# FFN phase: second-operand subtractions and residual adds moved from GpSimd to the Vector engine, with the down-projection schedule and the last normalisation rearranged

A Trainium2 kernel in raw Bass, reviewed for correctness before it was run.

## The reference

~~~python
import math
import jax, jax.numpy as jnp
from jax import lax
import numpy as np
D_MODEL = 1024
BATCH = 1
SEQ = 2048
DEPTH = 1
CHUNK = 64
HEAD_DIM = 64
ROPE_THETA = 10000.0
EPS = 1e-6
NEG = -1e30
MIX_W = D_MODEL
SWA_WIDTH = MIX_W // 2
SWA_Q_HEADS = SWA_WIDTH // HEAD_DIM
SWA_KV_HEADS = 2
SWA_GROUP = SWA_Q_HEADS // SWA_KV_HEADS
SWA_WINDOW = 128
SWA_WIN_CHUNKS = SWA_WINDOW // CHUNK
DIFF_WIDTH = MIX_W - SWA_WIDTH
DIFF_V_DIM = 2 * HEAD_DIM
DIFF_HEADS = DIFF_WIDTH // DIFF_V_DIM
Q_BLOCK = 128
D_FF = -(-8 * D_MODEL // (3 * 256)) * 256
IN_WIDTHS = [SWA_Q_HEADS * HEAD_DIM, SWA_KV_HEADS * HEAD_DIM, SWA_KV_HEADS * HEAD_DIM,
             DIFF_HEADS * 2 * HEAD_DIM, DIFF_HEADS * 2 * HEAD_DIM, DIFF_HEADS * DIFF_V_DIM]
IN_W = sum(IN_WIDTHS)
IN_SPLITS = [int(v) for v in np.cumsum(IN_WIDTHS)[:-1]]
kernel_name = "hybrid_swa_sink_diff_attn_block"
def rms_norm(x, g):
    xf = x.astype(jnp.float32)
    y = xf * lax.rsqrt(jnp.mean(xf * xf, axis=-1, keepdims=True) + EPS)
    return (y * g.astype(jnp.float32)).astype(x.dtype)
def rope_tables(seq):
    inv = 1.0 / (ROPE_THETA ** (jnp.arange(0, HEAD_DIM, 2, dtype=jnp.float32) / HEAD_DIM))
    pos = jnp.arange(seq, dtype=jnp.float32)
    ang = pos[:, None] * inv[None, :]
    return jnp.cos(ang), jnp.sin(ang)
def apply_rope(t, cos, sin):
    x1, x2 = jnp.split(t.astype(jnp.float32), 2, axis=-1)
    c = cos[None, :, None, :]
    s = sin[None, :, None, :]
    return jnp.concatenate([x1 * c - x2 * s, x2 * c + x1 * s], axis=-1).astype(t.dtype)
def swa_sink_attention(q, k, v, sinks):
    b, s, hq, d = q.shape
    nc = s // CHUNK
    qb = q.reshape(b, nc, CHUNK, SWA_KV_HEADS, SWA_GROUP, d)
    def band(t):
        tc = t.reshape(b, nc, CHUNK, SWA_KV_HEADS, d)
        pad = jnp.pad(tc, ((0, 0), (SWA_WIN_CHUNKS - 1, 0), (0, 0), (0, 0), (0, 0)))
        return jnp.concatenate([pad[:, i:i + nc] for i in range(SWA_WIN_CHUNKS)], axis=2)
    kb, vb = band(k), band(v)
    scores = jnp.einsum('bncugd,bnmud->bnugcm', qb, kb).astype(jnp.float32) * (HEAD_DIM ** -0.5)
    slot_chunk = jnp.arange(SWA_WIN_CHUNKS * CHUNK) // CHUNK
    key_chunk = jnp.arange(nc)[:, None] - (SWA_WIN_CHUNKS - 1) + slot_chunk[None, :]
    valid = key_chunk >= 0
    scores = jnp.where(valid[None, :, None, None, None, :], scores, NEG)
    sink = sinks.astype(jnp.float32).reshape(SWA_KV_HEADS, SWA_GROUP)[None, None, :, :, None, None]
    sink = jnp.broadcast_to(sink, scores.shape[:-1] + (1,))
    p = jax.nn.softmax(jnp.concatenate([scores, sink], axis=-1), axis=-1)[..., :-1]
    out = jnp.einsum('bnugcm,bnmud->bncugd', p.astype(v.dtype), vb)
    return out.reshape(b, s, hq * d)
def diff_attention(q, k, v, lam, subln_g, lambda_init):
    b, s, h2, d = q.shape
    h = h2 // 2
    nqb = s // Q_BLOCK
    qb = q.reshape(b, nqb, Q_BLOCK, h2, d).transpose(1, 0, 3, 2, 4)
    kt = k.transpose(0, 2, 1, 3)
    vt = v.transpose(0, 2, 1, 3)
    key_chunk = jnp.arange(s) // CHUNK
    def block(args):
        qi, idx = args
        q_chunk = (idx * Q_BLOCK + jnp.arange(Q_BLOCK)) // CHUNK
        sc = jnp.einsum('bhqd,bhkd->bhqk', qi, kt).astype(jnp.float32) * (HEAD_DIM ** -0.5)
        mask = key_chunk[None, :] <= q_chunk[:, None]
        sc = jnp.where(mask[None, None], sc, NEG)
        p = jax.nn.softmax(sc, axis=-1).reshape(b, h, 2, Q_BLOCK, s)
        a = p[:, :, 0] - lam * p[:, :, 1]
        return jnp.einsum('bhqk,bhkv->bhqv', a.astype(vt.dtype), vt)
    o = lax.map(block, (qb, jnp.arange(nqb)))
    o = o.transpose(1, 0, 3, 2, 4).reshape(b, s, h, DIFF_V_DIM)
    o = rms_norm(o, subln_g) * (1.0 - lambda_init)
    return o.reshape(b, s, h * DIFF_V_DIM)
def setup_inputs(seed: int = 0) -> dict:
    key = jax.random.key(seed)
    ks = jax.random.split(key, 16)
    nrm = lambda k, shape, scale: jax.random.normal(k, shape, dtype=jnp.float32) * scale
    gain = lambda k, shape: 1.0 + 0.02 * jax.random.normal(k, shape, dtype=jnp.float32)
    return {
        "x": nrm(ks[0], (BATCH, SEQ, D_MODEL), 1.0),
        "w_in": nrm(ks[1], (DEPTH, D_MODEL, IN_W), D_MODEL ** -0.5),
        "swa_sinks": nrm(ks[2], (DEPTH, SWA_Q_HEADS), 1.0),
        "diff_lambda_q1": nrm(ks[3], (DEPTH, HEAD_DIM), 0.1),
        "diff_lambda_k1": nrm(ks[4], (DEPTH, HEAD_DIM), 0.1),
        "diff_lambda_q2": nrm(ks[5], (DEPTH, HEAD_DIM), 0.1),
        "diff_lambda_k2": nrm(ks[6], (DEPTH, HEAD_DIM), 0.1),
        "diff_subln": gain(ks[7], (DEPTH, DIFF_V_DIM)),
        "w_out": nrm(ks[8], (DEPTH, MIX_W, D_MODEL), MIX_W ** -0.5),
        "norm_mix_pre": gain(ks[9], (DEPTH, D_MODEL)),
        "norm_mix_post": gain(ks[10], (DEPTH, D_MODEL)),
        "norm_ffn_pre": gain(ks[11], (DEPTH, D_MODEL)),
        "norm_ffn_post": gain(ks[12], (DEPTH, D_MODEL)),
        "w_gate": nrm(ks[13], (DEPTH, D_MODEL, D_FF), D_MODEL ** -0.5),
        "w_up": nrm(ks[14], (DEPTH, D_MODEL, D_FF), D_MODEL ** -0.5),
        "w_down": nrm(ks[15], (DEPTH, D_FF, D_MODEL), D_FF ** -0.5),
    }
def reference(x, w_in, swa_sinks, diff_lambda_q1, diff_lambda_k1, diff_lambda_q2, diff_lambda_k2,
              diff_subln, w_out, norm_mix_pre, norm_mix_post, norm_ffn_pre, norm_ffn_post,
              w_gate, w_up, w_down):
    b, s, _ = x.shape
    cos, sin = rope_tables(s)
    for l in range(DEPTH):
        lambda_init = 0.8 - 0.6 * math.exp(-0.3 * l)
        h = rms_norm(x, norm_mix_pre[l])
        proj = h @ w_in[l]
        qa, ka, va, qd, kd, vd = jnp.split(proj, IN_SPLITS, axis=-1)
        qa = apply_rope(qa.reshape(b, s, SWA_Q_HEADS, HEAD_DIM), cos, sin)
        ka = apply_rope(ka.reshape(b, s, SWA_KV_HEADS, HEAD_DIM), cos, sin)
        va = va.reshape(b, s, SWA_KV_HEADS, HEAD_DIM)
        out_a = swa_sink_attention(qa, ka, va, swa_sinks[l])
        qd = apply_rope(qd.reshape(b, s, 2 * DIFF_HEADS, HEAD_DIM), cos, sin)
        kd = apply_rope(kd.reshape(b, s, 2 * DIFF_HEADS, HEAD_DIM), cos, sin)
        vd = vd.reshape(b, s, DIFF_HEADS, DIFF_V_DIM)
        lam = (jnp.exp(jnp.sum(diff_lambda_q1[l].astype(jnp.float32) * diff_lambda_k1[l].astype(jnp.float32)))
               - jnp.exp(jnp.sum(diff_lambda_q2[l].astype(jnp.float32) * diff_lambda_k2[l].astype(jnp.float32)))
               + lambda_init)
        out_b = diff_attention(qd, kd, vd, lam, diff_subln[l], lambda_init)
        mixed = jnp.concatenate([out_a, out_b], axis=-1) @ w_out[l]
        x = x + rms_norm(mixed, norm_mix_post[l])
        h = rms_norm(x, norm_ffn_pre[l])
        f = (jax.nn.silu(h @ w_gate[l]) * (h @ w_up[l])) @ w_down[l]
        x = x + rms_norm(f, norm_ffn_post[l])
    return x
_drawn_inputs = setup_inputs
def setup_inputs(seed=0):
    import zlib
    import numpy as np
    out = dict(_drawn_inputs(seed))
    spreads = {}
    factors = {'swa_sinks': 8.0,
     'diff_lambda_q2': 8.0,
     'diff_subln': 3.296,
     'norm_mix_post': 3.53,
     'norm_ffn_pre': 3.402,
     'norm_ffn_post': 5.009}
    for name, (base, spread) in spreads.items():
        noise = np.random.default_rng([zlib.crc32(name.encode()), seed]).standard_normal(out[name].shape)
        drawn = base * np.exp(spread * noise) if base else spread * noise
        out[name] = __import__('jax').numpy.asarray(drawn.astype(out[name].dtype))
    for name, factor in factors.items():
        out[name] = (out[name] * factor).astype(out[name].dtype)
    return out
~~~

## The kernel before

This version passed the check below.

Parts that the change does not touch are left out, as marked.

~~~python
from contextlib import ExitStack
import numpy as np
import concourse.bass as bass
from concourse import mybir
F32 = mybir.dt.float32
F32R = mybir.dt.float32r
BF16 = mybir.dt.bfloat16
ALU = mybir.AluOpType
ACT = mybir.ActivationFunctionType
AX = mybir.AxisListType
P = 128
S = 2048
D = 1024
TILES = S // P
KC = D // P
HD = 64
EPS = 1e-6
NEG = -1e30
SCALE = HD ** -0.5
QA = 512
KV = 128
WA = QA + 2 * KV
SH = QA // HD
SG = KV // HD
DW = 512
DH = 4
WB = 3 * DW
VD = 2 * HD
LAMBDA_INIT = 0.8 - 0.6
DF = 2816
FC = DF // P
HT = 512
FFN_BASE = 16896
AREA = 16384
# ... lines 35 to 73 left out
class Memory:
# ... lines 75 to 77 left out
    def sb(self, name, shape, dt=F32):
# ... lines 79 to 82 left out
        return self.ctx.enter_context(self.nc.sbuf_tensor(f"{self.phase}_{name}", shape, dt, align_bytes=align))
    def psum(self):
        return self.ctx.enter_context(self.nc.psum_tensor(f"{self.phase}_psum", [P, 8, 512], F32))
    def sem(self, name):
        self.semaphores.append(self.nc.alloc_semaphore(name=f"{self.phase}_{name}"))
# ... lines 88 to 105 left out
def proj_phase(nc, x, w_in, g_pre, sinks, rope, swa_t, q_s, k_s, v_s):
    PASS = 2 * TILES
    WV, WQ, WK = WA + 2 * DW, WA, WA + DW
    RAW = 8
# ... lines 110 to 112 left out
    FIRST = {"q": 0, "kv": KC, "v": 2 * KC, "dk": 3 * KC, "dq": 4 * KC}
# ... lines 114 to 125 left out
    BANK = {("s", 0): 0, ("s", 1): 1, ("s", 2): 2, ("s", 3): 3, ("a", 2): 0, ("a", 3): 1, ("x", 0): 2, ("x", 1): 3,
# ... lines 127 to 129 left out
    with ExitStack() as ctx:
# ... lines 131 to 195 left out
        D_SLOT = {"q": 0, "k": 1}
        D_HL = {"q": dq_hl, "k": dk_hl}
# ... lines 198 to 770 left out
S_SLOTS, T_SLOTS, A_SLOTS, Q_SLOTS = 5, 2, 4, 4
KINDS = {
# ... lines 773 to 787 left out
COMBINED_BY = ("A", "B", "A", "B")
COPIED_BY = ("H", "G", "H", "G")
# ... lines 790 to 857 left out
def diff_attn(nc, q_s, k_s, v_s, lambdas, mixed):
# ... lines 859 to 863 left out
    S_BANKS, T_BANKS, O_BANK = range(S_SLOTS), range(S_SLOTS, S_SLOTS + T_SLOTS), S_SLOTS + T_SLOTS
# ... lines 865 to 869 left out
    with ExitStack() as ctx:
# ... lines 871 to 929 left out
        with nc.Block() as block:
            @block.sync
            def _(sp):
                met = (lam_loaded, 64)
                STORE_LAG = 3
# ... lines 935 to 1049 left out
            def _(dve):
# ... lines 1051 to 1059 left out
                def perform(h, what, s, *rest):
# ... lines 1061 to 1092 left out
                    elif what == "B":
# ... lines 1094 to 1097 left out
                        dve.scalar_tensor_tensor(probs[:, q, 0, cols], probs[:, q, 1, cols], factor[:, r:r + 1],
                                                 probs[:, q, 0, cols], ALU.mult, ALU.add).then_inc(combined, 1)
                    elif what == "G":
                        c, = rest
# ... lines 1102 to 1159 left out
def out_proj(nc, x, swa_t, mixed, w_out, subln, g_post, g_ffn, x_mid, hop_s, hops):
# ... lines 1161 to 1173 left out
    SC = QA // P
    HW = D // 2
    RAW = 6
    pieces = [(c, slice(n * HW, (n + 1) * HW)) for n in range(2) for c in range(KC)]
    with ExitStack() as ctx:
# ... lines 1179 to 1220 left out
        with nc.Block() as block:
            @block.sync
            def _(sp):
# ... lines 1224 to 1229 left out
                def store_tile(sp, k, i):
                    p = k % 2
                    at = steady(lambda t: t * P, k, i)
                    wait_apart(sp, (consts_loaded, 16), (x_added, steady(lambda t: t + 1, k, i)))
                    sp.dma_start(x_mid[bass.ds(at, P), :], x_new[:, p, :]).then_inc(x_stored[p], 16)
                    if k % 2 == 1:
# ... lines 1236 to 1244 left out
                for n, (c, cols) in enumerate(pieces):
# ... lines 1246 to 1248 left out
                    if n == KC - 1:
                        sp.dma_start(post_row[:, :], g_post.unsqueeze(0).broadcast_to([P, D])).then_inc(rows_loaded, 16)
                        sp.dma_start(ffn_row[:, :], g_ffn.unsqueeze(0).broadcast_to([P, D])).then_inc(rows_loaded, 16)
                for n in range(2):
                    sp.dma_start(xb[:, n, :], x[n * P:(n + 1) * P, :]).then_inc(x_loaded[n], 16)
                for k, i in tiles(sp):
                    p = k % 2
# ... lines 1256 to 1258 left out
                    if k >= 1:
                        store_tile(sp, k - 1, i)
                        if k + 1 < TILES:
                            at = steady(lambda t: (t + 1) * P, k, i)
                            sp.dma_start(xb[:, 1 - p, :], x[bass.ds(at, P), :]).then_inc(x_loaded[1 - p], 16)
                    if k == 10:
                        for s in h_stored:
# ... lines 1266 to 1274 left out
            def _(pool):
# ... lines 1276 to 1283 left out
                def y_rstd_of(k, i):
                    q = k % 2
                    pool.wait_ge(y_squared, steady(lambda t: 2 * t + 2, k, i))
                    if k >= 2:
                        pool.wait_ge(y_normed, steady(lambda t: 2 * t - 2, k, i))
                    pool.tensor_tensor(y_rstd[:, q:q + 1], y_ss[:, q, 0:1], y_ss[:, q, 1:2], ALU.add).then_inc(pool_step, 1)
                    wait_apart(pool, (consts_made, 3), (pool_step, steady(lambda t: 3 * t + 1, k, i)))
                    pool_rstd(pool, y_rstd[:, q:q + 1], y_rstd[:, q:q + 1], D, half[:, :], pool_step,
                              steady(lambda t: 3 * t + 2, k, i)).then_inc(y_rstd_ready, 1)
                def add_x(k, i):
                    q = k % 2
                    pool.wait_ge(x_loaded[q], steady(lambda t: 16 * (t // 2 + 1), k, i))
                    if k >= 2:
                        pool.wait_ge(x_stored[q], steady(lambda t: 16 * (t // 2), k, i))
                        pool.wait_ge(h_ready, steady(lambda t: t - 1, k, i))
                    pool.wait_ge(y_normed, steady(lambda t: 2 * t + 2, k, i))
                    pool.tensor_tensor(x_new[:, q, :], y_norm[:, q, :], xb[:, q, :], ALU.add).then_inc(x_added, 1)
                def x_rstd_of(k, i):
                    q = k % 2
# ... lines 1303 to 1330 left out
            def _(act):
# ... lines 1332 to 1348 left out
                def square_x(k, i):
                    q = k % 2
                    act.wait_ge(x_added, steady(lambda t: t + 1, k, i))
                    if k >= 1:
                        act.wait_ge(x_rstd_ready, steady(lambda t: t, k, i))
                    act.activation(x_junk[:, :], x_new[:, q, :], ACT.Square, accum_out=x_ss[:, q:q + 1]).then_inc(x_squared, 1)
                def copy_h(k, i):
                    q = k // 2 % 2
                    for n in range(2):
# ... lines 1358 to 1361 left out
                        act.activation(ht[:, q, to, :, :], ps[:, t_banks.bank("h", k, n), :].rearrange("p (c n) -> p c n", n=P),
                                       ACT.Copy).then_inc(h_copied, 1)
                def hop_half(n, e):
                    act.wait_ge(hop_loaded[n], 16)
                    act.activation(hops[n][:, 0, 2 * e:2 * e + 2, :], hops[n][:, 1, 2 * e:2 * e + 2, :].bitcast(F32), ACT.Copy)\
# ... lines 1367 to 1388 left out
            def _(dve):
# ... lines 1390 to 1394 left out
                def norm_y(k, i):
                    q = k % 2
                    dve.wait_ge(y_rstd_ready, steady(lambda t: t + 1, k, i))
                    if k >= 2:
                        dve.wait_ge(x_added, steady(lambda t: t - 1, k, i))
                    for n in range(2):
                        at = slice(n * HW, (n + 1) * HW)
                        dve.scalar_tensor_tensor(y_norm[:, q, at], ps[:, y_banks.bank("y", k, n), :], y_rstd[:, q:q + 1],
                                                 post_row[:, at], ALU.mult, ALU.mult).then_inc(y_normed, 1)
                def norm_x(k, i):
                    q = k % 2
# ... lines 1406 to 1408 left out
                    dve.scalar_tensor_tensor(h_row[:, :], x_new[:, q, :], x_rstd[:, q:q + 1], ffn_row[:, :],
                                             ALU.mult, ALU.mult).then_inc(h_ready, 1)
                def t_of(k):
                    q = k // 2 % 2
# ... lines 1413 to 1416 left out
                    dve.tensor_tensor(ht[:, q, T2, :, :], ht[:, q, B22, :, :], ht[:, q, T1, :, :], ALU.subtract).then_inc(t_made, 1)
                def hop_half(n, e):
                    dve.wait_ge(hop_hi, 2 * n + e + 1)
                    at = hops[n][:, 1, 2 * e:2 * e + 2, :]
                    dve.tensor_tensor(at, at.bitcast(F32), hops[n][:, 0, 2 * e:2 * e + 2, :].bitcast(F32), ALU.subtract)\
                        .then_inc(hop_split, 1)
                dve.wait_ge(consts_loaded, 16)
                dve.tensor_scalar(sub_col[:, :], sub_col[:, :], 1.0 - LAMBDA_INIT, None, ALU.mult).then_inc(sub_scaled, 1)
                dve.wait_ge(sub_scaled, 1)
                lo_m(0, None)
                for n, (c, cols) in enumerate(pieces):
                    dve.wait_ge(w_hi_done, n + 1)
                    dve.scalar_tensor_tensor(w_lo[:, c, cols], w_raw[:, n % RAW, :], 1.0 if c < SC else sub_col[:, 0:1],
                                             w_hi[:, c, cols].bitcast(F32), ALU.mult, ALU.subtract).then_inc(w_lo_done, 1)
                dve.wait_ge(rows_loaded, 32)
                for k, i in tiles(dve):
# ... lines 1433 to 1523 left out
def ffn(nc, hop_s, hops, x_mid, g_s, y_s, w_gate, w_up, w_down, g_post, out):
    PAIRS = 2
    NJ = FC // 2
    UP = 14 * NJ
    DOWN = 7 * NJ
    UNITS = UP + 2 * DOWN
    USED = UP + DOWN - 7
    R = 7
    X_READ, W_READ = 5, 3
    AGAIN = (2, 3, 4, 5)
# ... lines 1534 to 1541 left out
    with ExitStack() as ctx:
# ... lines 1543 to 1551 left out
        hop_hi = [m.sem(f"hop_hi{n}") for n in range(7)]
        hop_split = [m.sem(f"hop_split{n}") for n in range(7)]
        step_loaded = [m.sem(f"step_loaded{n}") for n in range(8)]
        s_made, w_hi_done, w_split, used = m.sem("s_made"), m.sem("w_hi_done"), m.sem("w_split"), m.sem("used")
        copied, added, silu_done, gated = m.sem("copied"), m.sem("added"), m.sem("silu_done"), m.sem("gated")
        go_made = m.sem("go_made")
        go_stored = [m.sem(f"go_stored{n}") for n in range(7)]
        b_made, y_done, y_copied, y_added = m.sem("b_made"), m.sem("y_done"), m.sem("y_copied"), m.sem("y_added")
        squared, pool_step, rstd_ready = m.sem("squared"), m.sem("pool_step"), m.sem("rstd_ready")
        y_normed, x_loaded, x_added, dve_x_added = (m.sem(n) for n in ("y_normed", "x_loaded", "x_added", "dve_x_added"))
        last_x_loaded = m.sem("last_x_loaded")
        y_stored, y_loaded, stored, last_stored = (m.sem(n) for n in ("y_stored", "y_loaded", "stored", "last_stored"))
        def product_done(p, g):
            return used, USED * p + g + 1
        def step_done(p, t):
            i, c = divmod(t, NJ)
            if c == NJ - 1:
                return y_done, 4 * (7 * p + i + 1)
            return used, USED * p + UP + t - i + 1
        def unit_done(n):
            p, g = divmod(n, UNITS)
            return product_done(p, g) if g < UP else step_done(p, (g - UP) // 2)
        def step_at(p, t):
            r = ring_at[t]
            return step_loaded[r], 32 * (p * ring_uses[r] + ring_turn[t] + 1)
        def step_split(p, t):
            return w_split, UNITS * p + UP + 2 * t + 2
        def unit_source(n):
# ... lines 1580 to 1605 left out
        with nc.Block() as block:
            @block.sync
            def _(sp):
# ... lines 1609 to 1616 left out
                def load_a(p, t):
                    i, c = divmod(t, NJ)
                    r = ring_at[t]
                    sp.wait_ge(go_stored[i], 16 * (NJ * p + c + 1))
                    sp.dma_start(ring[:, 2 * r, :], g_s[p, i, c, :, :]).then_inc(step_loaded[r], 16)
                def load_b(p, t):
                    i, c = divmod(t, NJ)
                    r = ring_at[t]
                    half_of, e = ((0, 0), (1, 0), (1, 1), (0, 0), (0, 1), (1, 1), (0, 1))[i]
                    to = keep[:, c, :] if i == 0 else ring[:, 2 * r + 1, :]
                    sp.dma_start(to, w_down[half_of, c, :, e * HT:(e + 1) * HT]).then_inc(step_loaded[r], 16)
                def load_step(p, t):
                    if ring_before(t) is not None:
                        sp.wait_ge(*step_split(p, ring_before(t)))
                    load_a(p, t)
                    load_b(p, t)
                def up(p):
                    for j in range(NJ):
                        n = NJ * p + j
                        split = UNITS * p + 14 * j
                        if p == 1 and j == 0:
                            sp.wait_ge(y_added, 16)
                            for k in range(4):
                                sp.dma_start(y_s[k, :, :], y1[:, k, :]).then_inc(y_stored, 16)
                        if j + 2 < NJ:
                            for v in range(2):
# ... lines 1643 to 1668 left out
                            load_step(p, 9)
                        store_go(p, j, S1, go_made, 4 * n + 1)
                        store_go(p, j, C11, gated, 4 * n + 4)
                        store_go(p, j, C12, go_made, 4 * n + 2)
                        store_go(p, j, S2, go_made, 4 * n + 3)
                        store_go(p, j, S4, go_made, 4 * n + 4)
                def load_x(tile, p, h, semaphore):
                    for k in range(4):
                        sp.dma_start(tile[:, k, :], x_mid[row(p, h, k):row(p, h, k) + P, :]).then_inc(semaphore, 16)
                def store_rows(tile, p, h, group):
                    for k in range(4):
                        sp.wait_ge(x_added, 4 * group + k + 1)
                        sp.dma_start(out[row(p, h, k):row(p, h, k) + P, :], tile[:, k, :]).then_inc(stored, 16)
                def down(p):
                    for t in range(10, DOWN - 1):
                        load_step(p, t)
                        if p == 0 and t == 22:
                            sp.wait_ge(*product_done(0, UP - 1))
                            load_hop(1, 2)
                            load_hop(1, 3)
                        if p == 1 and t == 12:
                            sp.wait_ge(*product_done(1, UP - 1))
                            for k in range(4):
                                sp.dma_start(b.y_back[:, k, :], y_s[k, :, :]).then_inc(y_loaded, 16)
                            load_x(b.x_back, 0, 0, x_loaded)
                        if p == 1 and t == 38:
                            store_rows(b.y_back, 0, 0, 1)
                            load_x(b.x_back, 1, 0, last_x_loaded)
                        if t == 60:
                            load_x(b.x_in, p, 1, x_loaded)
                        if p == 0 and t == 68:
                            sp.wait_ge(*step_split(0, 5 * NJ - 1))
                            load_hop(1, 0)
                            load_hop(1, 1)
                    if p == 0:
                        sp.wait_ge(*step_split(0, DOWN - 6))
                        for u in range(2):
                            for v in range(2):
                                load_raw(1, 0, v, u)
                    store_rows(y2, p, 1, 2 * p)
                    load_step(p, DOWN - 1)
                    if p == 0:
                        load_hop(1, 4)
                        sp.wait_ge(stored, 64)
                        load_hop(1, 5)
                        sp.wait_ge(*step_split(0, DOWN - 1))
                        for u in range(2):
                            for v in range(2):
                                load_raw(1, 1, v, u)
                for u in range(2):
                    for v in range(2):
# ... lines 1720 to 1723 left out
                    for v in range(2):
                        load_raw(0, 1, v, u)
                for i in (5, 6):
                    load_hop(0, i)
                sp.dma_start(post_row[:, :], g_post.unsqueeze(0).broadcast_to([P, D])).then_inc(post_loaded, 16)
                for p in range(PAIRS):
                    up(p)
                    down(p)
                for k in range(4):
                    sp.wait_ge(*((x_added, 12 + k // 2 + 1) if k % 2 == 0 else (dve_x_added, k // 2 + 1)))
                    sp.dma_start(out[row(1, 0, k):row(1, 0, k) + P, :], y1[:, k, :]).then_inc(last_stored, 16)
                sp.wait_ge(stored, 3 * 64)
                sp.wait_ge(last_stored, 64)
            @block.gpsimd
            def _(pool):
                pool.memset(half[:, :], -0.5).then_inc(consts_made, 1)
                pool.wait_ge(consts_made, 1)
                def a_of(p, j):
                    n = NJ * p + j
                    pool.wait_ge(gated, 4 * n + 3)
                    pool.wait_ge(go_stored[S1], 16 * n)
                    pool.tensor_tensor(go[:, S1, :], go[:, C12, :], go[:, C22, :], ALU.add).then_inc(go_made, 1)
                    pool.wait_ge(gated, 4 * n + 4)
                    pool.wait_ge(go_made, 4 * n + 1)
                    pool.tensor_tensor(go[:, C12, :], go[:, C11, :], go[:, C12, :], ALU.subtract).then_inc(go_made, 1)
                    pool.wait_ge(go_stored[S2], 16 * n)
                    pool.tensor_tensor(go[:, S2, :], go[:, S1, :], go[:, C11, :], ALU.subtract).then_inc(go_made, 1)
                    pool.wait_ge(go_made, 4 * n + 3)
                    pool.wait_ge(go_stored[S4], 16 * n)
                    pool.tensor_tensor(go[:, S4, :], go[:, C21, :], go[:, S2, :], ALU.subtract).then_inc(go_made, 1)
                def b_of(p, t):
                    i, c = divmod(t, NJ)
                    raw = ring[:, 2 * ring_at[t] + 1, :]
                    pool.wait_ge(*step_at(p, t))
                    if i in (1, 2):
                        pool.wait_ge(*step_split(p, t - NJ))
                        pool.tensor_tensor(keep[:, c, :], raw, keep[:, c, :], ALU.subtract).then_inc(b_made, 1)
                    elif i == 3:
                        pool.wait_ge(b_made, 4 * NJ * p + t - 2 * NJ + 1)
                        pool.tensor_tensor(raw, keep[:, c, :], raw, ALU.subtract).then_inc(b_made, 1)
                    else:
                        pool.wait_ge(*step_split(p, t - 2 * NJ))
                        pool.wait_ge(b_made, 4 * NJ * p + t - 2 * NJ + 1)
                        pool.tensor_tensor(keep[:, c, :], raw, keep[:, c, :], ALU.subtract).then_inc(b_made, 1)
                def rstd_of(group):
                    pool.wait_ge(squared, 4 * group + 4)
                    if group:
                        pool.wait_ge(y_normed, 4 * group)
                    pool_rstd(pool, rstd[:, :], ss[:, 0, :], D, half[:, :], pool_step, group + 1).then_inc(rstd_ready, 1)
                def add_x(y, x, group, k):
                    pool.wait_ge(*((x_loaded, 64 * group + 64) if group < 3 else (last_x_loaded, 64)))
                    pool.wait_ge(y_normed, 4 * group + k + 1)
                    pool.tensor_tensor(y[:, k, :], y[:, k, :], x[:, k, :], ALU.add).then_inc(x_added, 1)
                for p in range(PAIRS):
                    for j in range(NJ):
                        a_of(p, j)
                    for t in range(NJ, 5 * NJ):
                        b_of(p, t)
                        if p == 1 and t == 27:
                            rstd_of(1)
                        if p == 1 and 28 <= t < 32:
                            add_x(b.y_back, b.x_back, 1, t - 28)
                    rstd_of(2 * p)
                    for k in range(4):
                        add_x(y2, b.x_in, 2 * p, k)
                pool.wait_ge(y_normed, 12)
                for k in range(4):
                    pool.wait_ge(squared, 12 + 4 + k + 1)
                    pool.tensor_tensor(ss[:, 0, k:k + 1], ss[:, 0, k:k + 1], ss[:, 1, k:k + 1], ALU.add).then_inc(pool_step, 1)
                    pool.wait_ge(pool_step, 3 + 2 * k + 1)
                    pool_rstd(pool, rstd[:, k:k + 1], ss[:, 0, k:k + 1], D, half[:, 0:1], pool_step, 3 + 2 * k + 2)\
                        .then_inc(rstd_ready, 1)
                for k in (0, 2):
                    add_x(y1, b.x_back, 3, k)
            @block.scalar
            def _(act):
                done = [0]
                def hi_until(n):
                    while done[0] <= min(n, PAIRS * UNITS - 1):
                        n_ = done[0]
                        source, ready = unit_source(n_)
                        act.wait_ge(*ready)
                        if n_ >= R:
                            act.wait_ge(*unit_done(n_ - R))
                        act.activation(a_hi[:, n_ % R, :], source, ACT.Copy).then_inc(w_hi_done, 1)
                        done[0] += 1
                def hop_half(p, i, e):
                    act.wait_ge(hop_loaded[i], 16 * (p + (i >= 2)))
                    act.activation(hop[i][:, 0, 2 * e:2 * e + 2, :], hop[i][:, 1, 2 * e:2 * e + 2, :].bitcast(F32), ACT.Copy)\
# ... lines 1813 to 1815 left out
                def up_slot(p, j, q):
# ... lines 1817 to 1848 left out
                    if q == 14:
                        act.wait_ge(added, 6 * n + 5)
                        act.activation(s[:, 0, :], s[:, 0, :], ACT.Silu).then_inc(silu_done, 1)
                def square(y, group, k):
                    if k == 0 and group:
                        act.wait_ge(rstd_ready, group)
                    act.wait_ge(squared, 4 * group + k)
                    act.activation(b.junk[:, :], y[:, k, :], ACT.Square, accum_out=ss[:, 0, k:k + 1]).then_inc(squared, 1)
                def down_step(p, t):
                    i, c = divmod(t, NJ)
                    if t == 0:
                        up_slot(p, NJ - 1, 14)
                    hi_until(UNITS * p + UP + 2 * t + 6)
                    if c == NJ - 1 and i in (0, 2, 3):
                        for k in range(4):
                            act.wait_ge(y_done, 4 * (7 * p + i) + k + 1)
                            to = {0: y1[:, k, 0:HT], 2: y1[:, k, HT:D], 3: y2[:, k, HT:D]}[i]
                            act.activation(to, ps[:, 4 + k, :], ACT.Copy).then_inc(y_copied, 1)
                    if p == 0 and 24 <= t < 28:
                        hop_half(1, 2 + (t - 24) // 2, t % 2)
                    if p == 1 and 14 <= t < 18:
                        act.wait_ge(y_loaded, 64)
                        square(b.y_back, 1, t - 14)
                    if 57 <= t < 61:
                        act.wait_ge(y_added, 16 * p + 4 + t - 57 + 1)
                        square(y2, 2 * p, t - 57)
                    if p == 0 and 67 <= t < 71:
                        hop_half(1, (t - 67) // 2, (t - 67) % 2)
                    if p == 1 and 69 <= t < 73:
                        k = t - 69
                        act.wait_ge(y_added, 16 + 8 + k + 1)
                        if k == 0:
                            act.wait_ge(rstd_ready, 3)
                        act.wait_ge(squared, 12 + k)
                        act.activation(b.junk[:, 0:HT], y1[:, k, HT:D], ACT.Square, accum_out=ss[:, 0, k:k + 1]).then_inc(squared, 1)
                hi_until(5)
                for p in range(PAIRS):
# ... lines 1886 to 1899 left out
                for k in range(4):
                    act.wait_ge(y_added, 16 + 12 + k + 1)
                    act.wait_ge(squared, 16 + k)
                    act.activation(b.junk[:, 0:HT], y1[:, k, 0:HT], ACT.Square, accum_out=ss[:, 1, k:k + 1]).then_inc(squared, 1)
            @block.vector
            def _(dve):
                done = [0]
                def lo_until(n):
                    while done[0] <= min(n, PAIRS * UNITS - 1):
                        n_ = done[0]
                        dve.wait_ge(w_hi_done, n_ + 1)
                        dve.tensor_tensor(a_lo[:, n_ % R, :], unit_source(n_)[0], a_hi[:, n_ % R, :].bitcast(F32), ALU.subtract)\
                            .then_inc(w_split, 1)
                        done[0] += 1
                def hop_half(p, i, e):
                    dve.wait_ge(hop_hi[i], 2 * (p + (i >= 2) - 1) + e + 1)
                    at = hop[i][:, 1, 2 * e:2 * e + 2, :]
                    dve.tensor_tensor(at, at.bitcast(F32), hop[i][:, 0, 2 * e:2 * e + 2, :].bitcast(F32), ALU.subtract)\
                        .then_inc(hop_split[i], 1)
                def s_of(p, j, x, v):
                    n = 8 * (NJ * p + j)
                    turn = 16 * (p * len(range(j % 2, NJ, 2)) + j // 2 + 1)
                    a, c = w_raw[:, j % 2, v, 0, :], w_raw[:, j % 2, v, 1, :]
                    first, second = slice(0, HT), slice(HT, D)
                    split = UNITS * p + 14 * j
                    if x == 1:
                        dve.wait_ge(raw_loaded[j % 2][v][1], turn)
                        if j > 0:
                            dve.wait_ge(w_split, split - 14 + 10 + v + 1)
# ... lines 1929 to 1937 left out
                    if x == 4:
                        dve.wait_ge(w_split, split + 2 + v + 1)
                        dve.wait_ge(s_made, n + 4 + v + 1)
                        dve.tensor_tensor(s1[:, v, :], a[:, second], a[:, first], ALU.subtract).then_inc(s_made, 1)
                def add_bank(to, bank):
                    return dve.tensor_tensor(to, ps[:, bank, :], to, ALU.add)
                def up_slot(p, j, q):
                    n = NJ * p + j
                    x, w = 4 * (j % 2), 4 * (j % 2) + 1
                    if q == 7:
                        dve.wait_ge(copied, 6 * n + 5)
                        add_bank(s[:, 3, :], w).then_inc(added, 1)
                    if q == 8:
                        dve.wait_ge(copied, 6 * n + 6)
                        add_bank(go[:, C22, :], w + 2).then_inc(added, 1)
                    if q == 9:
                        dve.wait_ge(silu_done, 4 * n + 1)
                        dve.wait_ge(added, 6 * n + 2)
                        dve.tensor_tensor(go[:, C22, :], go[:, C22, :], s[:, 3, :], ALU.mult).then_inc(gated, 1)
                    if q == 10:
                        dve.wait_ge(*product_done(p, 14 * j + 9))
                        dve.wait_ge(silu_done, 4 * n + 2)
                        dve.wait_ge(go_made, 4 * n)
                        dve.wait_ge(go_stored[C21], 16 * n)
                        dve.tensor_tensor(go[:, C21, :], ps[:, x + 2, :], s[:, 2, :], ALU.mult).then_inc(gated, 1)
                    if q == 11:
                        dve.wait_ge(*product_done(p, 14 * j + 10))
                        add_bank(s[:, 1, :], w).then_inc(added, 1)
                    if q == 12:
                        dve.wait_ge(*product_done(p, 14 * j + 11))
                        add_bank(go[:, C12, :], w + 2).then_inc(added, 1)
                    if q == 13:
                        dve.wait_ge(silu_done, 4 * n + 3)
                        dve.wait_ge(added, 6 * n + 4)
                        dve.tensor_tensor(go[:, C12, :], go[:, C12, :], s[:, 1, :], ALU.mult).then_inc(gated, 1)
                        dve.wait_ge(*product_done(p, 14 * j + 12))
                        add_bank(s[:, 0, :], x).then_inc(added, 1)
                    if q == 14:
                        dve.wait_ge(*product_done(p, 14 * j + 13))
                        add_bank(go[:, C11, :], x + 2).then_inc(added, 1)
                    if q == 15:
                        dve.wait_ge(silu_done, 4 * n + 4)
                        dve.wait_ge(added, 6 * n + 6)
                        dve.tensor_tensor(go[:, C11, :], go[:, C11, :], s[:, 0, :], ALU.mult).then_inc(gated, 1)
                def norm(y, group, k):
                    if group == 0 and k == 0:
                        dve.wait_ge(post_loaded, 16)
                    dve.wait_ge(rstd_ready, group + 1 if group < 3 else 3 + k + 1)
                    dve.scalar_tensor_tensor(y[:, k, :], y[:, k, :], rstd[:, k:k + 1], post_row[:, :], ALU.mult, ALU.mult)\
                        .then_inc(y_normed, 1)
                def add_c11(p, k):
                    dve.wait_ge(y_done, 4 * (7 * p + 6) + k + 1)
                    add_bank(y1[:, k, 0:HT], 4 + k).then_inc(y_added, 1)
                def down_step(p, t):
                    if t in (0, 1):
                        up_slot(p, NJ - 1, 14 + t)
                    if t in (4 * NJ, 4 * NJ + 1):
                        for k in range(2 * (t - 4 * NJ), 2 * (t - 4 * NJ) + 2):
                            dve.wait_ge(y_copied, 12 * p + 8 + k + 1)
                            add_bank(y2[:, k, HT:D], k).then_inc(y_added, 1)
                    if t in (5 * NJ, 5 * NJ + 1):
                        for k in range(2 * (t - 5 * NJ), 2 * (t - 5 * NJ) + 2):
                            dve.wait_ge(y_done, 4 * (7 * p + 4) + k + 1)
                            dve.tensor_copy(y2[:, k, 0:HT], ps[:, 4 + k, :]).then_inc(y_added, 1)
                    if t in (6 * NJ, 6 * NJ + 1):
                        for k in range(2 * (t - 6 * NJ), 2 * (t - 6 * NJ) + 2):
                            dve.wait_ge(y_done, 4 * (7 * p + 5) + k + 1)
                            add_bank(y1[:, k, HT:D], k).then_inc(y_added, 1)
                    if p == 0 and t == DOWN - 1:
                        s_of(1, 0, 2, 0)
                        s_of(1, 0, 2, 1)
                    lo_until(UNITS * p + UP + 2 * t + 5)
                    if p == 0 and t in (DOWN - 3, DOWN - 2):
                        for v in range(2):
                            s_of(1, 0, 1 if t == DOWN - 3 else 3, v)
                    if p == 0 and 24 <= t < 28:
                        hop_half(1, 2 + (t - 24) // 2, t % 2)
                    if p == 1 and 19 <= t < 23:
                        norm(b.y_back, 1, t - 19)
                    if 62 <= t < 66:
                        norm(y2, 2 * p, t - 62)
                    if p == 0 and 67 <= t < 71:
                        hop_half(1, (t - 67) // 2, (t - 67) % 2)
                lo_until(1)
                for v in range(2):
                    s_of(0, 0, 1, v)
                lo_until(3)
                for x in (3, 2, 4):
                    for v in range(2):
                        s_of(0, 0, x, v)
                for p in range(PAIRS):
                    for g in range(UP):
# ... lines 2030 to 2047 left out
                        if p == 0 and 2 <= g < 12:
                            hop_half(0, g // 2 + 1, g % 2)
                        if p == 1 and g in (2, 3, 5, 6, 9, 10):
                            i, e = ((4, 0), (4, 1), (5, 0), (5, 1), (6, 0), (6, 1))[(2, 3, 5, 6, 9, 10).index(g)]
                            hop_half(1, i, e)
                    for t in range(DOWN):
                        down_step(p, t)
                for k in range(4):
                    add_c11(1, k)
                for k in range(4):
                    norm(y1, 3, k)
                    if k % 2 == 1:
                        dve.wait_ge(last_x_loaded, 64)
                        dve.wait_ge(y_normed, 12 + k + 1)
                        dve.tensor_tensor(y1[:, k, :], y1[:, k, :], b.x_back[:, k, :], ALU.add).then_inc(dve_x_added, 1)
            @block.tensor
            def _(pe):
                def multiply_up(p, j, q):
                    i, v = divmod(q, 2)
                    n, unit = NJ * p + j, UNITS * p + 14 * j + q
                    x = 4 * (j % 2) + 2 * v
                    bank = x + 1 if i in (1, 5) else x
                    pe.wait_ge(w_split, unit + 1)
                    if j == 0 and v == 0 and p + (i >= 2) > 0:
# ... lines 2072 to 2074 left out
                    elif i == 0 and v == 0 and p > 0:
                        pe.wait_ge(y_added, 16 * (p - 1) + (12 if j == 0 else 16))
                    elif i == 1 and j >= 2:
                        pe.wait_ge(added, 6 * (n - 2) + W_READ + v)
# ... lines 2079 to 2093 left out
                def multiply_down(p, t):
# ... lines 2095 to 2097 left out
                    for k in range(4):
                        bank = k if i in (1, 5) else 4 + k
                        if c == 0:
# ... lines 2101 to 2104 left out
                            elif i in (2, 3, 4):
                                pe.wait_ge(y_copied, 12 * p + 4 * (i - 2) + k + 1)
                            elif i == 5:
                                pe.wait_ge(y_added, 16 * p + k + 1)
                            elif i == 6:
                                pe.wait_ge(y_added, 16 * p + 4 + k + 1)
                        at = slice(k * P, (k + 1) * P)
                        for x_, (g, w) in enumerate(((a_hi, a_hi), (a_hi, a_lo), (a_lo, a_hi))):
# ... lines 2113 to 2126 left out
def hybrid_block(nc, x, w_in, sinks, lambda_q1, lambda_k1, lambda_q2, lambda_k2, subln, w_out, g_mix_pre, g_mix_post,
                 g_ffn_pre, g_ffn_post, w_gate, w_up, w_down, rope, out):
    def scratch(name, shape):
        return nc.dram_tensor(name, shape, F32, kind="Internal").ap()
# ... lines 2131 to 2142 left out
    with nc.sbuf_tensor("hop_slab", [P, 8320], F32):
# ... lines 2144 to 2151 left out
_INS = ['x', 'w_in', 'swa_sinks', 'diff_lambda_q1', 'diff_lambda_k1', 'diff_lambda_q2', 'diff_lambda_k2', 'diff_subln',
        'w_out', 'norm_mix_pre', 'norm_mix_post', 'norm_ffn_pre', 'norm_ffn_post', 'w_gate', 'w_up', 'w_down']
def kernel(**inputs):
# ... lines 2155 to 2166 left out
    for name in _INS + ['rope']:
        a = _np.ascontiguousarray(laid_out[name])
        arrays[f"in_{name}_dram"] = a
        args.append(nc.dram_tensor(f"in_{name}_dram", a.shape, _mybir.dt.from_np(a.dtype), kind="ExternalInput").ap())
    args.append(nc.dram_tensor("out_0_dram", (S, D), _mybir.dt.float32, kind="ExternalOutput").ap())
# ... lines 2172 to 2175 left out
~~~

## The change

The change takes the `w_down` operand combinations (`b_of`) and the residual additions (`add_x`) off GpSimd and runs them on the Vector engine, four steps ahead of their use. Loads, hop splits, squares, norms and adds are spread over other down steps so that no engine gets a burst of work. For the last row group, the gain is multiplied in early by `scale`. Once the reciprocal root is known, one fused multiply-add per row block then finishes the output.

~~~diff
--- before.py
+++ after.py
@@ -1557,9 +1557,9 @@
         go_made = m.sem("go_made")
         go_stored = [m.sem(f"go_stored{n}") for n in range(7)]
         b_made, y_done, y_copied, y_added = m.sem("b_made"), m.sem("y_done"), m.sem("y_copied"), m.sem("y_added")
         squared, pool_step, rstd_ready = m.sem("squared"), m.sem("pool_step"), m.sem("rstd_ready")
-        y_normed, x_loaded, x_added, dve_x_added = (m.sem(n) for n in ("y_normed", "x_loaded", "x_added", "dve_x_added"))
+        y_normed, x_loaded, x_added, y_scaled = (m.sem(n) for n in ("y_normed", "x_loaded", "x_added", "y_scaled"))
         last_x_loaded = m.sem("last_x_loaded")
         y_stored, y_loaded, stored, last_stored = (m.sem(n) for n in ("y_stored", "y_loaded", "stored", "last_stored"))
         def product_done(p, g):
             return used, USED * p + g + 1
@@ -1674,10 +1674,10 @@
                         store_go(p, j, S4, go_made, 4 * n + 4)
                 def load_x(tile, p, h, semaphore):
                     for k in range(4):
                         sp.dma_start(tile[:, k, :], x_mid[row(p, h, k):row(p, h, k) + P, :]).then_inc(semaphore, 16)
-                def store_rows(tile, p, h, group):
-                    for k in range(4):
+                def store_rows(tile, p, h, group, rows=range(4)):
+                    for k in rows:
                         sp.wait_ge(x_added, 4 * group + k + 1)
                         sp.dma_start(out[row(p, h, k):row(p, h, k) + P, :], tile[:, k, :]).then_inc(stored, 16)
                 def down(p):
                     for t in range(10, DOWN - 1):
@@ -1685,29 +1685,30 @@
                         if p == 0 and t == 22:
                             sp.wait_ge(*product_done(0, UP - 1))
                             load_hop(1, 2)
                             load_hop(1, 3)
-                        if p == 1 and t == 12:
+                        if p == 1 and t == 10:
                             sp.wait_ge(*product_done(1, UP - 1))
                             for k in range(4):
                                 sp.dma_start(b.y_back[:, k, :], y_s[k, :, :]).then_inc(y_loaded, 16)
                             load_x(b.x_back, 0, 0, x_loaded)
-                        if p == 1 and t == 38:
+                        if p == 1 and t == 40:
                             store_rows(b.y_back, 0, 0, 1)
                             load_x(b.x_back, 1, 0, last_x_loaded)
                         if t == 60:
                             load_x(b.x_in, p, 1, x_loaded)
-                        if p == 0 and t == 68:
+                        if p == 0 and t == 64:
                             sp.wait_ge(*step_split(0, 5 * NJ - 1))
                             load_hop(1, 0)
                             load_hop(1, 1)
                     if p == 0:
                         sp.wait_ge(*step_split(0, DOWN - 6))
                         for u in range(2):
                             for v in range(2):
                                 load_raw(1, 0, v, u)
-                    store_rows(y2, p, 1, 2 * p)
+                    store_rows(y2, p, 1, 2 * p, (0, 1))
                     load_step(p, DOWN - 1)
+                    store_rows(y2, p, 1, 2 * p, (2, 3))
                     if p == 0:
                         load_hop(1, 4)
                         sp.wait_ge(stored, 64)
                         load_hop(1, 5)
@@ -1729,9 +1730,9 @@
                 for p in range(PAIRS):
                     up(p)
                     down(p)
                 for k in range(4):
-                    sp.wait_ge(*((x_added, 12 + k // 2 + 1) if k % 2 == 0 else (dve_x_added, k // 2 + 1)))
+                    sp.wait_ge(x_added, 12 + k + 1)
                     sp.dma_start(out[row(1, 0, k):row(1, 0, k) + P, :], y1[:, k, :]).then_inc(last_stored, 16)
                 sp.wait_ge(stored, 3 * 64)
                 sp.wait_ge(last_stored, 64)
             @block.gpsimd
@@ -1750,52 +1751,26 @@
                     pool.tensor_tensor(go[:, S2, :], go[:, S1, :], go[:, C11, :], ALU.subtract).then_inc(go_made, 1)
                     pool.wait_ge(go_made, 4 * n + 3)
                     pool.wait_ge(go_stored[S4], 16 * n)
                     pool.tensor_tensor(go[:, S4, :], go[:, C21, :], go[:, S2, :], ALU.subtract).then_inc(go_made, 1)
-                def b_of(p, t):
-                    i, c = divmod(t, NJ)
-                    raw = ring[:, 2 * ring_at[t] + 1, :]
-                    pool.wait_ge(*step_at(p, t))
-                    if i in (1, 2):
-                        pool.wait_ge(*step_split(p, t - NJ))
-                        pool.tensor_tensor(keep[:, c, :], raw, keep[:, c, :], ALU.subtract).then_inc(b_made, 1)
-                    elif i == 3:
-                        pool.wait_ge(b_made, 4 * NJ * p + t - 2 * NJ + 1)
-                        pool.tensor_tensor(raw, keep[:, c, :], raw, ALU.subtract).then_inc(b_made, 1)
-                    else:
-                        pool.wait_ge(*step_split(p, t - 2 * NJ))
-                        pool.wait_ge(b_made, 4 * NJ * p + t - 2 * NJ + 1)
-                        pool.tensor_tensor(keep[:, c, :], raw, keep[:, c, :], ALU.subtract).then_inc(b_made, 1)
                 def rstd_of(group):
                     pool.wait_ge(squared, 4 * group + 4)
                     if group:
                         pool.wait_ge(y_normed, 4 * group)
                     pool_rstd(pool, rstd[:, :], ss[:, 0, :], D, half[:, :], pool_step, group + 1).then_inc(rstd_ready, 1)
-                def add_x(y, x, group, k):
-                    pool.wait_ge(*((x_loaded, 64 * group + 64) if group < 3 else (last_x_loaded, 64)))
-                    pool.wait_ge(y_normed, 4 * group + k + 1)
-                    pool.tensor_tensor(y[:, k, :], y[:, k, :], x[:, k, :], ALU.add).then_inc(x_added, 1)
                 for p in range(PAIRS):
                     for j in range(NJ):
                         a_of(p, j)
-                    for t in range(NJ, 5 * NJ):
-                        b_of(p, t)
-                        if p == 1 and t == 27:
-                            rstd_of(1)
-                        if p == 1 and 28 <= t < 32:
-                            add_x(b.y_back, b.x_back, 1, t - 28)
+                    if p == 1:
+                        rstd_of(1)
                     rstd_of(2 * p)
-                    for k in range(4):
-                        add_x(y2, b.x_in, 2 * p, k)
                 pool.wait_ge(y_normed, 12)
                 for k in range(4):
                     pool.wait_ge(squared, 12 + 4 + k + 1)
                     pool.tensor_tensor(ss[:, 0, k:k + 1], ss[:, 0, k:k + 1], ss[:, 1, k:k + 1], ALU.add).then_inc(pool_step, 1)
                     pool.wait_ge(pool_step, 3 + 2 * k + 1)
                     pool_rstd(pool, rstd[:, k:k + 1], ss[:, 0, k:k + 1], D, half[:, 0:1], pool_step, 3 + 2 * k + 2)\
                         .then_inc(rstd_ready, 1)
-                for k in (0, 2):
-                    add_x(y1, b.x_back, 3, k)
             @block.scalar
             def _(act):
                 done = [0]
                 def hi_until(n):
@@ -1863,18 +1838,18 @@
                         for k in range(4):
                             act.wait_ge(y_done, 4 * (7 * p + i) + k + 1)
                             to = {0: y1[:, k, 0:HT], 2: y1[:, k, HT:D], 3: y2[:, k, HT:D]}[i]
                             act.activation(to, ps[:, 4 + k, :], ACT.Copy).then_inc(y_copied, 1)
-                    if p == 0 and 24 <= t < 28:
-                        hop_half(1, 2 + (t - 24) // 2, t % 2)
-                    if p == 1 and 14 <= t < 18:
+                    if p == 0 and t in (24, 26, 28, 30):
+                        hop_half(1, 2 + (t - 24) // 4, (t - 24) // 2 % 2)
+                    if p == 1 and 6 <= t < 10:
                         act.wait_ge(y_loaded, 64)
-                        square(b.y_back, 1, t - 14)
+                        square(b.y_back, 1, t - 6)
                     if 57 <= t < 61:
                         act.wait_ge(y_added, 16 * p + 4 + t - 57 + 1)
                         square(y2, 2 * p, t - 57)
-                    if p == 0 and 67 <= t < 71:
-                        hop_half(1, (t - 67) // 2, (t - 67) % 2)
+                    if p == 0 and 59 <= t < 63:
+                        hop_half(1, (t - 59) // 2, (t - 59) % 2)
                     if p == 1 and 69 <= t < 73:
                         k = t - 69
                         act.wait_ge(y_added, 16 + 8 + k + 1)
                         if k == 0:
@@ -1915,8 +1890,22 @@
                     dve.wait_ge(hop_hi[i], 2 * (p + (i >= 2) - 1) + e + 1)
                     at = hop[i][:, 1, 2 * e:2 * e + 2, :]
                     dve.tensor_tensor(at, at.bitcast(F32), hop[i][:, 0, 2 * e:2 * e + 2, :].bitcast(F32), ALU.subtract)\
                         .then_inc(hop_split[i], 1)
+                def b_of(p, t):
+                    i, c = divmod(t, NJ)
+                    raw = ring[:, 2 * ring_at[t] + 1, :]
+                    dve.wait_ge(*step_at(p, t))
+                    if i in (1, 2):
+                        dve.wait_ge(*step_split(p, t - NJ))
+                        dve.tensor_tensor(keep[:, c, :], raw, keep[:, c, :], ALU.subtract).then_inc(b_made, 1)
+                    elif i == 3:
+                        dve.wait_ge(b_made, 4 * NJ * p + t - 2 * NJ + 1)
+                        dve.tensor_tensor(raw, keep[:, c, :], raw, ALU.subtract).then_inc(b_made, 1)
+                    else:
+                        dve.wait_ge(*step_split(p, t - 2 * NJ))
+                        dve.wait_ge(b_made, 4 * NJ * p + t - 2 * NJ + 1)
+                        dve.tensor_tensor(keep[:, c, :], raw, keep[:, c, :], ALU.subtract).then_inc(b_made, 1)
                 def s_of(p, j, x, v):
                     n = 8 * (NJ * p + j)
                     turn = 16 * (p * len(range(j % 2, NJ, 2)) + j // 2 + 1)
                     a, c = w_raw[:, j % 2, v, 0, :], w_raw[:, j % 2, v, 1, :]
@@ -1981,21 +1970,29 @@
                         dve.tensor_tensor(go[:, C11, :], go[:, C11, :], s[:, 0, :], ALU.mult).then_inc(gated, 1)
                 def norm(y, group, k):
                     if group == 0 and k == 0:
                         dve.wait_ge(post_loaded, 16)
-                    dve.wait_ge(rstd_ready, group + 1 if group < 3 else 3 + k + 1)
+                    dve.wait_ge(rstd_ready, group + 1)
                     dve.scalar_tensor_tensor(y[:, k, :], y[:, k, :], rstd[:, k:k + 1], post_row[:, :], ALU.mult, ALU.mult)\
                         .then_inc(y_normed, 1)
+                def add_x(y, x, group, k):
+                    dve.wait_ge(x_loaded, 64 * group + 64)
+                    dve.wait_ge(y_normed, 4 * group + k + 1)
+                    dve.tensor_tensor(y[:, k, :], y[:, k, :], x[:, k, :], ALU.add).then_inc(x_added, 1)
+                def scale(n, k):
+                    at = slice(n * HT, (n + 1) * HT)
+                    dve.wait_ge(squared, 12 + 4 * (1 - n) + k + 1)
+                    dve.tensor_tensor(y1[:, k, at], y1[:, k, at], post_row[:, at], ALU.mult).then_inc(y_scaled, 1)
                 def add_c11(p, k):
                     dve.wait_ge(y_done, 4 * (7 * p + 6) + k + 1)
                     add_bank(y1[:, k, 0:HT], 4 + k).then_inc(y_added, 1)
                 def down_step(p, t):
                     if t in (0, 1):
                         up_slot(p, NJ - 1, 14 + t)
-                    if t in (4 * NJ, 4 * NJ + 1):
-                        for k in range(2 * (t - 4 * NJ), 2 * (t - 4 * NJ) + 2):
-                            dve.wait_ge(y_copied, 12 * p + 8 + k + 1)
-                            add_bank(y2[:, k, HT:D], k).then_inc(y_added, 1)
+                    if 4 * NJ <= t < 4 * NJ + 4:
+                        k = t - 4 * NJ
+                        dve.wait_ge(y_copied, 12 * p + 8 + k + 1)
+                        add_bank(y2[:, k, HT:D], k).then_inc(y_added, 1)
                     if t in (5 * NJ, 5 * NJ + 1):
                         for k in range(2 * (t - 5 * NJ), 2 * (t - 5 * NJ) + 2):
                             dve.wait_ge(y_done, 4 * (7 * p + 4) + k + 1)
                             dve.tensor_copy(y2[:, k, 0:HT], ps[:, 4 + k, :]).then_inc(y_added, 1)
@@ -2009,16 +2006,24 @@
                     lo_until(UNITS * p + UP + 2 * t + 5)
                     if p == 0 and t in (DOWN - 3, DOWN - 2):
                         for v in range(2):
                             s_of(1, 0, 1 if t == DOWN - 3 else 3, v)
-                    if p == 0 and 24 <= t < 28:
-                        hop_half(1, 2 + (t - 24) // 2, t % 2)
-                    if p == 1 and 19 <= t < 23:
-                        norm(b.y_back, 1, t - 19)
-                    if 62 <= t < 66:
-                        norm(y2, 2 * p, t - 62)
-                    if p == 0 and 67 <= t < 71:
-                        hop_half(1, (t - 67) // 2, (t - 67) % 2)
+                    if NJ <= t + 4 < 5 * NJ:
+                        b_of(p, t + 4)
+                    if p == 0 and t in (24, 26, 28, 30):
+                        hop_half(1, 2 + (t - 24) // 4, (t - 24) // 2 % 2)
+                    if p == 0 and 59 <= t < 63:
+                        hop_half(1, (t - 59) // 2, (t - 59) % 2)
+                    if p == 1 and t in (12, 16, 20, 24):
+                        norm(b.y_back, 1, (t - 12) // 4)
+                    if p == 1 and t in (14, 18, 22, 26):
+                        add_x(b.y_back, b.x_back, 1, (t - 14) // 4)
+                    if t in (63, 65, 69, 71):
+                        norm(y2, 2 * p, (63, 65, 69, 71).index(t))
+                    if t in (64, 68, 70, 72):
+                        add_x(y2, b.x_in, 2 * p, (64, 68, 70, 72).index(t))
+                    if p == 1 and t >= 73:
+                        scale(1, t - 73)
                 lo_until(1)
                 for v in range(2):
                     s_of(0, 0, 1, v)
                 lo_until(3)
@@ -2053,14 +2058,15 @@
                     for t in range(DOWN):
                         down_step(p, t)
                 for k in range(4):
                     add_c11(1, k)
+                dve.wait_ge(last_x_loaded, 64)
                 for k in range(4):
-                    norm(y1, 3, k)
-                    if k % 2 == 1:
-                        dve.wait_ge(last_x_loaded, 64)
-                        dve.wait_ge(y_normed, 12 + k + 1)
-                        dve.tensor_tensor(y1[:, k, :], y1[:, k, :], b.x_back[:, k, :], ALU.add).then_inc(dve_x_added, 1)
+                    scale(0, k)
+                    dve.wait_ge(rstd_ready, 3 + k + 1)
+                    dve.wait_ge(y_scaled, 4 + k + 1)
+                    dve.scalar_tensor_tensor(y1[:, k, :], y1[:, k, :], rstd[:, k:k + 1], b.x_back[:, k, :], ALU.mult, ALU.add)\
+                        .then_inc(x_added, 1)
             @block.tensor
             def _(pe):
                 def multiply_up(p, j, q):
                     i, v = divmod(q, 2)
~~~

## The check

The check is the build for the chip, then a run in the instruction-level simulator with its race detector on. The run must end, and the outputs must be finite and agree with the reference within bounds. The ways it can end:

A. it passes
B. a data race: two accesses to the same memory (SBUF, PSUM or DRAM) that nothing orders, a PSUM bank conflict among them
C. a semaphore race: a wait that different increments can meet, or an increment or clear that is not ordered with a wait and can change what the wait sees
D. deadlock or hang: instructions wait on each other for ever, whether the build finds the cycle, the simulator stops, or the run times out
E. NaN or inf turns up in an output or on the way
F. wrong values: finite, but they differ from the reference by more than the check allows
G. a read of memory that was never written or still holds another tile's data, or an access out of bounds
H. the build refuses the kernel: no space, an operand or instruction that the hardware rules do not allow, or a check of the builder such as low-precision accumulation
I. the chip stops the program with an error

## The review, before the run

Constants: NJ = 11, UP = 154, DOWN = 77, UNITS = 308.

**Deadlock from `b_of` on the Vector engine.** In `down_step(t)`, `lo_until(UNITS * p + UP + 2 * t + 5)` splits through step t+2. `b_of(p, t + 4)` follows, so steps through t+3 are made before that `lo_until`. ScalarE's `hi_until(... + 2 * t + 6)` reaches the first unit of step t+3, and the `b_of` operand of that step was made in Vector step t-1. That Vector step needs only hi unit 2t+3, which ScalarE issues in its own step t-1. There is no cycle.
- `step_split(p, t - NJ)` at t+4 is step t-7, already split.
- `step_at(p, t + 4)` needs a ring slot. With eight slots (inferred from the eight `step_loaded` semaphores) that is the split of step t-4, and even three slots would do.
- `b_made` still counts 44 per pair in the same order, so its thresholds hold.

**Data order in `keep` and `raw`.** ScalarE's read is covered by `w_hi_done`, then `w_split`. The in-place `i == 3` case waits for `b_made` of step t-11. The `i == 4` case waits both for the split of t-22 and for the `i == 3` read. These waits also cover the same-engine read-after-write, which the Trainium skill ("VectorE: DVE Perf Modes") says program order alone does not make safe.

**ScalarE now waits earlier than SP's loop index.**
- p = 1: at t = 6 ScalarE waits `y_loaded` 64, issued after `load_step(1, 10)`. By then ScalarE has made hi units through UP+18 and Vector can split through step 8. Step 10 needs an older slot, `go_stored[0]` at 352 and `product_done(1, UP - 1)`, none of which depends on ScalarE beyond t = 6.
- p = 0: at t = 59 ScalarE waits for hop 0, issued after `load_step(0, 64)`. Hi units through UP+124 allow splits through step 61, while slot reuse needs about step 56. `step_split(0, 54)` is earlier still.

**Hop indices.** Steps 24, 26, 28, 30 give (2,0), (2,1), (3,0), (3,1). Steps 59 to 62 give (0,0), (0,1), (1,0), (1,1). Both engines use the same formula.

**Counts.**
- `x_added` has one incrementer, Vector: 1–4, 5–8, 9–12, 13–16. These match `4 * group + k + 1` and `12 + k + 1`.
- `x_loaded` steps through 64, 128, 192, and each new load is issued after the previous group's wait was met.
- `y_normed` ends at 12, which is what Pool waits for.
- `rstd_ready` ends at 7 and `pool_step` is unchanged.
- `stored` reaches 192.

**`store_rows` split around `load_step(DOWN - 1)`.** Rows 0 and 1 need Vector t = 64 and 68. Step 76 is needed only at t = 74. Rows 2 and 3 need t = 72. `load_hop(1, 4)` still follows all four `x_added` waits, and hop 5 still follows `stored` 64.

**Back rows.** Squares at t = 6–9 give `squared` 8, then `rstd_of(1)`, then norms at 12–24 and adds at 14–26. SP stores at t == 40 and refills `x_back` only after `x_added` 8.

**Final rows.** `scale(1, k)` waits `squared` 13+k, after ScalarE has read that half. `scale(0, k)` waits 17+k. The last operation waits `rstd_ready` 4+k, `y_scaled` 5+k and `last_x_loaded` 64. y·post·rstd + x is the old formula in another order.

**PSUM.** The bank k adds now run at t = 44–47. PE writes banks 4+k until step 55, where it waits `y_added` for each k. The skill's bank rule ("PSUM — Partial Sum Buffer") is kept.

**Least trust.** Buffers that share bytes, since the layout is not shown. Hops 0 and 1 are refilled at 64 instead of 68, and `b.junk` is written at 57–60 and, for p = 1, from t = 6. The refill keeps its explicit `step_split(0, 5 * NJ - 1)`. With eight slots, `load_step(68)` only implied step 60 split, which did not order the squares at 58–60 either, so the passing version argues against an overlap there. For p = 1, `product_done` and `go_stored[0]` for j = 10 close the earlier uses.

Chances: A 0.87, B 0.05, C 0.01, D 0.04, E 0.003, F 0.015, G 0.005, H 0.005, I 0.002.

Forecast: A.

## The result

The version passed the check. It also gave the right result on a Trainium2 chip.

## Why

**`b_of` on the Vector engine.** This is the riskiest move, because the Vector engine now makes an operand that it also splits. In `down_step(t)`, `lo_until(UNITS * p + UP + 2 * t + 5)` comes first and reaches the second unit of step t+2. The line `b_of(p, t + 4)` comes after it. The operand for step t+2 was therefore made in Vector step t-2, before that wait on `w_hi_done`.

ScalarE's `hi_until(UNITS * p + UP + 2 * t + 6)` reaches the first unit of step t+3. The operand for that step was made in Vector step t-1.

A lead of 2 would have closed a cycle. In code order the waiter is `lo_until` in Vector step t, which needs `w_hi_done` for step t+2. The holder is `b_of` for step t+2, later in the same Vector step, and ScalarE needs its `b_made`. That ScalarE waits for `b_made` is inferred, since `unit_source` is not printed in full. The variant was not run.

**`keep` and `raw`.** Kinds 1 and 2 wait `step_split(p, t - NJ)` before `keep` is overwritten. Kind 3 waits `b_made` of the step eleven earlier, which is the write it reads. Kind 4 waits the split of t-22 and `b_made` of t-11, so both the split of the old contents and the kind-3 read are done. These waits now also order the Vector engine against itself. Dropping them as "same engine" would have left that order to indirect chains, such as later `w_hi_done` waits, which ScalarE meets only after waiting `unit_done` of an earlier unit; this was not run.

**SP's last load against the stores.** SP reaches `load_step(p, DOWN - 1)` only after `x_added` for rows 0 and 1, made in Vector steps 64 and 68. The Vector engine needs units of step 76 first at t = 74, where `lo_until` reaches offset 2·74+5 = 153. If row 1's add had been placed at t = 74 or later, the Vector engine would wait in `lo_until` for step 76. SP's load of that step would stand behind a store waiting for that very add. Not run.

**Waits by ScalarE for loads that SP issues at a higher index.** For p = 1 at t = 6, `y_loaded` needs SP to pass `load_step(1, 10)`. By then ScalarE has made units through offset 18, so splits through step 8 can finish. For p = 0 at t = 59, hop 0 needs SP to pass `load_step(0, 64)` and the split of step 54. Units through offset 124 allow splits through step 61. Both margins rest on the ring depth, which the eight `step_loaded` semaphores suggest; the pass shows that the real reuse pattern fits.

**`x_added` with one owner.** All sixteen increments now come from the Vector engine in program order: four each for groups 0, 1 and 2, then four final ones. `4 * group + k + 1` and `12 + k + 1` therefore name exact rows. An add left on GpSimd and not ordered with the others could have made one count reachable in two ways.

**The last rows.** `scale(1, k)` waits `squared` 13+k and `scale(0, k)` waits 17+k, so the gain is applied only after ScalarE has squared the unscaled half. Scaling a half before its square had read it could have put the gain into the sum of squares and given wrong values. The final operation waits `y_scaled` 5+k, which covers both halves of row k, and `rstd_ready` 4+k. GpSimd's wait for `y_normed` 12 is still met: the final rows no longer add to that count, but groups 0, 1 and 2 give 4+4+4 = 12.

**Not settled.** Which bytes `b.junk`, `b.y_back` and the hop tiles share is not printed. The passing run with the race detector on shows no unordered overlap, but not how wide the margin is. Nothing shows whether the move saved time.

## On a chip

A simulator pass may leave open whether a chip would see stale data between two Vector instructions with no wait between them, which the Trainium skill ("VectorE: DVE Perf Modes") reports as measured on trn2. The code here puts `b_made`, `y_normed` and `y_scaled` waits in such places in the moved work, and this version did give the right result on a Trainium2 chip.

## The review in hindsight

The forecast of A was right. The step that decided it was placing `b_of(p, t + 4)` after `lo_until(... + 2 * t + 5)` in code order, and showing that the `b_of` operand of step t+3, the furthest step that ScalarE's `hi_until` reaches, was made in Vector step t-1: "There is no cycle." The count of `x_added` with a single incrementer and the waits on `squared` before each `scale` closed the semaphore and value questions.

Two points are inexact but did no harm. "Step 76 is needed only at t = 74" holds for the Vector engine; ScalarE's `hi_until` reaches the first unit of step 76 at t = 73, which holds up neither of the adds in Vector steps 64 and 68. The ring is taken as eight plain slots in turn, "inferred from the eight `step_loaded` semaphores", and the margins for ScalarE at t = 6 and t = 59 rest on it. `ring_before` and `ring_at` are not printed, so the review marked the inference and could not close it further.

It named shared bytes as the place of least trust. Its argument that the earlier version also left the squares at 58–60 unordered against the hop refill rests on the same inferred depth. The race detector reported nothing there.

## What to carry to other kernels

When producing an operand moves onto an engine that also consumes it, write that engine's program order for one trip and check that each operand is made before the first wait that depends on it, with the lead in numbers. Keep the waits that looked like cross-engine waits: on trn2 a Vector instruction can read stale what the previous Vector instruction wrote. When a semaphore changes owner, recount every increment against every threshold. When a scaling is moved earlier, check that every reader of the unscaled value has finished.
